# A change to a kernel

A Trainium2 kernel in raw Bass. Each change is traced through the code before it is run; then its result is given, and at the end why.

## The inputs

From the reference program:

~~~python
D_MODEL = 1024
BATCH = 1
SEQ = 256
DEPTH = 2
GRID_W = 64
CTX_LEN = 256
HEAD_DIM = 64
ROPE_THETA = 10000.0
Q_BLOCK = 128
MLA_HEADS = 8
MLA_Q_RANK = 256
MLA_KV_RANK = 128
MLA_NOPE = 64
MLA_ROPE = 32
MLA_V = 64
SWA_HEADS = 8
SWA_KV_HEADS = 2
SWA_GROUP = SWA_HEADS // SWA_KV_HEADS
WINDOW = 128
DIFF_HEADS = D_MODEL // (2 * HEAD_DIM)
D_FF = 2816
ALPHA = (2 * DEPTH) ** 0.25
BETA = (8 * DEPTH) ** -0.25
LN_EPS = 1e-5
RMS_EPS = 1e-6
NEG_INF = -1e30
N_EVEN = (DEPTH + 1) // 2
N_ODD = DEPTH // 2
EVEN_Q_SIZES = (MLA_Q_RANK, SWA_HEADS * HEAD_DIM)
EVEN_KV_SIZES = (MLA_KV_RANK, MLA_ROPE, SWA_KV_HEADS * HEAD_DIM, SWA_KV_HEADS * HEAD_DIM)
EVEN_Q_COLS = sum(EVEN_Q_SIZES)
EVEN_IN = EVEN_Q_COLS + sum(EVEN_KV_SIZES)
EVEN_OUT = MLA_HEADS * MLA_V + SWA_HEADS * HEAD_DIM
DIFF_QK_COLS = DIFF_HEADS * 2 * HEAD_DIM
ODD_IN = 3 * DIFF_QK_COLS
ODD_OUT = DIFF_HEADS * 2 * HEAD_DIM
DEPTH_2 = 1
D_MIX = 2 * D_MODEL
D_SSD = D_MIX // 2
D_SC = D_MIX - D_SSD
CHUNK = 128
def setup_inputs(seed=0):
    out = dict(first_inputs(seed))
    for name, value in second_inputs(seed + 1).items():
        if name != "x":
            out[name + "_2"] = value
    return out
def setup_inputs(seed=0):
    import zlib
    import numpy as np
    out = dict(_drawn_inputs(seed))
    spreads = {}
    factors = {'b_mod': 4.126,
     'ffn_conv_b': 6.977,
     'mla_q_norm': 8.0,
     'mla_w_qb': 3.184,
     'mla_kv_norm': 8.0,
     'swa_sink': 8.0,
     'diff_lam_q1': 3.116,
     'diff_lam_k2': 5.614,
     'diff_subln_g': 35.689,
     'sc_norm_2': 3.288,
     'norm_ffn_2': 2.896,
     'router_group_b_2': 33.216,
     'router_expert_b_2': 3.875,
     'norm_final_2': 22.785}
    for name, (base, spread) in spreads.items():
        noise = np.random.default_rng([zlib.crc32(name.encode()), seed]).standard_normal(out[name].shape)
        drawn = base * np.exp(spread * noise) if base else spread * noise
        out[name] = __import__('jax').numpy.asarray(drawn.astype(out[name].dtype))
    for name, factor in factors.items():
        out[name] = (out[name] * factor).astype(out[name].dtype)
    return out
~~~

## The kernel

This version passes the check below. Parts that the changes do not touch are left out, as marked.

~~~python
import math
from contextlib import ExitStack, nullcontext
import numpy as np
import concourse.bass as bass
from concourse import mybir
F32 = mybir.dt.float32
F32R = mybir.dt.float32r
ALU = mybir.AluOpType
ACT = mybir.ActivationFunctionType
AX = mybir.AxisListType
D = 1024
F = 2816
NF = F // 128
S = 256
# ... lines 15 to 38 left out
    at, n = {}, 0
# ... lines 40 to 48 left out
        at[name] = (n, cols)
# ... lines 50 to 52 left out
    at, n = {}, 0
# ... lines 54 to 59 left out
        at[name] = (n, cols)
# ... lines 61 to 82 left out
    at, n = const_layout()
# ... lines 84 to 123 left out
RAW = ("qb", "kvb", "mod", "modc", "eg", "eu", "ed")
FIRST_TILES = ((0, 128, "kept.qa", 0), (128, 128, "kept.qa", 1), (256, 128, "kept.kv"), (320, 96, "kept.kr"),
               (416, 128, "kept.ks"), (544, 128, "kept.vs"))
FIRST = 672
def chunk_plan():
# ... lines 129 to 137 left out
    p += [(("kvb", 0), 768)]
    for half in range(2):
        p += [(("qb", half), 768)] + [(("kvb", 1), 256)] * half
# ... lines 141 to 154 left out
        up = [(("eu", x, i), 2048) for i in range(2) for x in (e, partner(e))] if e < NP else []
# ... lines 156 to 159 left out
def ffn_plan(l):
    p = []
    for half in range(2):
        for i in range(HALF):
            f = HALF * half + i
            p.append((("gu", l, f), 2048))
# ... lines 166 to 183 left out
def host_chunk(x, key):
# ... lines 185 to 203 left out
    if kind == "kvb":
# ... lines 205 to 211 left out
    if kind == "gu":
# ... lines 213 to 251 left out
    at, n = vec_layout()
# ... lines 253 to 289 left out
    def up(self, name, *key):
        signal = name.split(".")[0]
        assert self.home.setdefault(signal, self.engine) == self.engine, name
        n = self.count[signal] = self.count.get(signal, 0) + 1
        assert self.value.setdefault((name,) + key, n) == n, (name, key)
        return (self.final[signal] if self.final else None), 1
    def at(self, name, *key):
        if not self.final:
            return None, 1
        return self.final[name.split(".")[0]], self.value[(name,) + key]
# ... lines 300 to 321 left out
def build(nc, wts, xin, meta, vecs, conds, csts, gains, out):
# ... lines 323 to 325 left out
    index = {key: n for n, (key, _) in enumerate(plan)}
    with ExitStack() as ctx:
        sb = lambda name, shape: ctx.enter_context(nc.sbuf_tensor(name, shape, F32))
        sem = lambda name: ctx.enter_context(nc.semaphore(name))
        X = sb("X", [128, 8, 512])
# ... lines 331 to 346 left out
        arena = sb("arena", [128, ARENA])
# ... lines 348 to 373 left out
        up, at = marks.up, marks.at
# ... lines 375 to 378 left out
        def B(*key):
            return ps[:, banks.of[key], :]
# ... lines 381 to 434 left out
        def act_high(e, n, ahead=3):
            for i in range(high_at[0], min(n + ahead, len(plan))):
                high_at[0] = i + 1
                if whole[i]:
                    continue
                e.wait_ge(*landed(i))
                if turn[i] >= SPLITS:
                    e.wait_ge(*at("used", chunk_of_turn[turn[i] - SPLITS]))
                e.activation(split_parts(i)[0], raw(i), ACT.Copy).then_inc(*up("high", i))
        def dve_low(e, n, ahead=2):
            short = plan[n][0][:2] == ("gu", 0) and plan[n][0][2] and n + 1 < len(plan) and plan[n + 1][0][0] == "mod"
# ... lines 446 to 452 left out
        def weights(e, n):
            if whole[n]:
                e.wait_ge(*landed(n))
                return raw(n)
            e.wait_ge(*at("low", n))
            return split_parts(n)
# ... lines 459 to 473 left out
        def four_tiles(e, cs, o, x, names, arrive, high=None):
            w = weights(e, cs[0])
# ... lines 476 to 500 left out
        def pe_mod(e, l, c):
            g, k, steps = mod_step(l, c)
            n = index["mod", l, c]
            w = weights(e, n)
# ... lines 505 to 523 left out
        def act_mod(e, l, c, ahead=3):
            g, k, steps = mod_step(l, c)
            n = index["mod", l, c]
            act_high(e, n, ahead)
            if k == steps - 1:
# ... lines 529 to 531 left out
                e.activation(mrow[:, :], B("mod", l, g), ACT.Copy).then_inc(*up("mrow", l, g))
# ... lines 533 to 568 left out
        def pe_block_mod(e, f):
            n = index["modc", f]
            w = weights(e, n)
# ... lines 572 to 578 left out
        def act_block_mod(e, f):
# ... lines 580 to 582 left out
            e.activation(mrow[:, 256 * (f % 2):256 * (f % 2) + 256], B("modc", f)[:, 0:256],
                         ACT.Copy).then_inc(*up("mrow", "block", f))
# ... lines 585 to 651 left out
        def pe_norm(e, N, between=(), warm=None):
# ... lines 653 to 659 left out
            if warm is not None:
                weights(e, warm)
# ... lines 662 to 667 left out
        def act_shift(e, N):
            e.wait_ge(*at("moments.shift_sums", N.tag))
            e.activation(N.SH, B("shift_sums", N.tag)[:, 0:N.q], ACT.Copy).then_inc(*up("shift_row", N.tag))
# ... lines 671 to 755 left out
        def act_norm(e, N, y, full=True):
# ... lines 757 to 759 left out
            if tag in ROOT_FIRST:
                c = index["dout", 3]
                act_high(e, c, next_pair(c))
# ... lines 763 to 766 left out
            for j in range(8):
# ... lines 768 to 776 left out
                e.activation(H[0][:, j, :], hb, ACT.Copy).then_inc(*up("norm_high", tag, j))
# ... lines 778 to 819 left out
        def pe_out_pair(e, key, src, arrive, n, tag):
            c = index[key + (0,)]
            bs = [bank(e, "out", key, m) for m in range(2)]
            two_tiles(e, c, weights(e, c), [ps[:, b, 0:n] for b in bs], src, key + (0,), True, (arrive,))
# ... lines 824 to 826 left out
        def pe_out(e, key, nk, src, arrive, n, mt_per, l, tag, mean=True, pair=False, between=()):
# ... lines 828 to 830 left out
            for i in range(1 if pair else 0, 8 // mt_per):
                c = index[key + (i,)]
                w = weights(e, c)
# ... lines 834 to 866 left out
        def act_out(e, key, mt_per, tag=None):
            for i in range(8 // mt_per):
                c = index[key + (i,)]
                if tag == "n11" and i == 6:
                    act_high(e, c, index["win", 1] + 1 - c)
                elif i < 8 // mt_per - 1 or tag not in ROOT_FIRST:
                    act_high(e, c, next_pair(c) if tag and i == 8 // mt_per - 1 or (tag, i) == ("n10", 1) else 3)
                if tag:
                    for j in range(i * mt_per, i * mt_per + mt_per):
                        act_out_sums(e, NORMS[tag], j)
                        if tag == "n10" and j == 2:
                            act_high(e, c, index["gu", 1, 0] + 1 - c)
# ... lines 879 to 916 left out
                    if j == 2 and tag in NORMS:
                        dve_shift(e, NORMS[tag], nxt)
        def ffn_parts(n):
            h2 = lambda a: PARTS[:, a * HALF * 512:a * HALF * 512 + HALF * n].rearrange("p (a b) -> p a b", a=HALF)
            return h2(0), h2(1)
        class Ffn:
            def __init__(self, l, n, arrive, tag):
                area(2 * HALF * 512)
                self.l, self.n, self.arrive, self.tag = l, n, arrive, tag
                self.T, self.SG = area(3, n), area(3, n)
        def pe_ffn(e, F_):
            l, n = F_.l, F_.n
            H = parts(8, n)
            for half in range(2):
                if half == 0:
                    bs = [(bank(e, "gate", l, f), bank(e, "up", l, f)) for f in range(2)]
                    if l:
                        pe_warm(e, bs[0][0], 2, split_parts(index["gu", l, 0])[0])
                    four_tiles(e, [index["gu", l, f] for f in range(2)], [[ps[:, b, 0:n] for b in bf] for bf in bs], H,
                               [("gu", l, f) for f in range(2)], ("norm_low", F_.arrive), ("norm_high", F_.arrive))
                for i in range(HALF):
                    f = HALF * half + i
                    if f < 2:
                        bg, bu = bs[f]
                    else:
                        c = index["gu", l, f]
                        w = weights(e, c)
                        bg, bu = bank(e, "gate", l, f), bank(e, "up", l, f)
                        two_tiles(e, c, w, (ps[:, bg, 0:n], ps[:, bu, 0:n]), H, ("gu", l, f), False)
                    banks.give(bg, "conv", l, f, 1)
                    banks.give(bu, "gated", l, f)
                    for m in MODS_OF.get(f, ()) if l == 0 else ():
                        pe_mod(e, 1, m)
                    if l and f == HALF + 4:
                        pe_joint_sums(e)
                pe_mod_end(e)
                pe_out(e, ("down", l, half), HALF, ffn_parts(n), lambda k: ("part_low", l, HALF * half + k), n, 1, l, F_.tag,
                       half == 1)
        def through(l, f):
            return index["gu", l, f + 2] + 1 - index["gu", l, f]
        def act_ffn(e, F_, put_off):
            l, n = F_.l, F_.n
            H2 = ffn_parts(n)
            for half in range(2):
                for i in range(HALF):
                    f = HALF * half + i
                    z = f % 3
                    c = index["gu", l, f]
                    if l == 0 or i == 0:
                        act_high(e, c, through(l, f) if f < 2 else 4 if f in MODS_OF else 3)
                    e.wait_ge(*at("tile", "gu", l, f))
                    if f >= 3:
# ... lines 969 to 980 stand in the diff
                    e.activation(H2[0][:, i, :], F_.SG[:, z, :], ACT.Copy).then_inc(*up("part_high", l, f))
                    if put_off:
                        put_off.pop(0)()
                    for m in MODS_OF.get(f, ()) if l == 0 else ():
                        act_mod(e, 1, m)
                act_out(e, ("down", l, half), 1, F_.tag if half else None)
        def dve_ffn(e, F_, gt_from, fold_next=None):
            l, n = F_.l, F_.n
            H2 = ffn_parts(n)
            nh = n // 256
            for half in range(2):
                for i in range(HALF):
                    f = HALF * half + i
                    z = f % 3
                    c = index["gu", l, f]
                    g3 = B("gate", l, f)[:, 0:n].rearrange("p (s t) -> p s t", s=nh)
                    t3 = F_.T[:, z, :].rearrange("p (s t) -> p s t", s=nh)
                    if l == 0 or i == 0:
                        dve_low(e, c, through(l, f) if f < 2 else 2)
                    e.wait_ge(*at("middle", l, f))
                    e.scalar_tensor_tensor(out=t3[:, :, 1:256], in0=g3[:, :, 0:255], scalar=V(f"cw{l}", f),
                                           in1=t3[:, :, 1:256], op0=ALU.mult, op1=ALU.add).then_inc(*up("conv", l, f, 0))
                    e.wait_ge(*at("conv", l, f, 0))
                    e.scalar_tensor_tensor(out=t3[:, :, 0:255], in0=g3[:, :, 1:256], scalar=V(f"cw{l}", 44 + f),
                                           in1=t3[:, :, 0:255], op0=ALU.mult, op1=ALU.add).then_inc(*up("conv", l, f, 1))
                    if l and i < HALF - 1:
                        dve_low(e, c, 3)
                    e.wait_ge(*at("silu", l, f))
                    e.wait_ge(*at("used", c))
                    e.tensor_tensor(F_.SG[:, z, :], F_.SG[:, z, :], B("up", l, f)[:, 0:n],
                                    ALU.mult).then_inc(*up("gated", l, f))
                    if l and f == 0:
                        dve_low(e, c, index["gu", 1, 3] + 1 - c)
                    e.wait_ge(*at("part_high", l, f))
                    e.tensor_tensor(H2[1][:, i, :], F_.SG[:, z, :], H2[0][:, i, :].bitcast(F32),
                                    ALU.subtract).then_inc(*up("part_low", l, f))
                    if l and i == HALF - 1:
                        dve_low(e, c, 3)
                    for m in MODS_OF.get(f, ()) if l == 0 else ():
                        dve_mod(e, 1, m)
                    if l and f == HALF + 2:
                        dve_joint_sums(e)
                    if l and f == HALF + 6:
                        dve_joint_copy(e)
                dve_mod_end(e)
                if half and fold_next:
                    dve_fold(e, *fold_next)
                key = ("down", l, half)
                dve_out(e, key, n, 1, l, 40, F_.tag if half else key,
                        ("y", ("down", l, 0)) if half else ("residual", gt_from))
        TMP0 = [None]
        turned_keys = []
# ... lines 1033 to 1050 left out
        QN, QM, KM, VM = area(2, 512), area(4, 512), area(4, 512), area(4, 512)
# ... lines 1052 to 1070 left out
        Qd = X[:, :, 256:512]
# ... lines 1072 to 1093 left out
        def pe_inputs(e):
            e.wait_ge(*at("cond"))
            pe_block_mod(e, 0)
            w = weights(e, index["abk", 0])
# ... lines 1098 to 1101 left out
            for k in range(8):
                c = index["abk", k // 2]
                w = weights(e, c)
# ... lines 1105 to 1141 left out
        def pe_tiles(e, c, tiles, ends=True, n=512, halfway=None):
            w = weights(e, c)
# ... lines 1144 to 1152 left out
        def act_keep(e, dst, m, name, done, n=512):
            e.wait_ge(*done)
            e.activation(dst, B(*name)[0:m, 0:n], ACT.Copy).then_inc(*up(*name))
# ... lines 1156 to 1175 left out
        def act_first_block(e, j):
# ... lines 1177 to 1184 left out
            e.activation(HP[0][:, j, :], HT[:, j % 3, :], ACT.Copy).then_inc(*up("h_high", j))
        def act_inputs(e):
            e.wait_ge(*COND)
            e.activation(scond[:, :], cond[:, 0:46], ACT.Silu).then_inc(*up("cond"))
            act_high(e, index["abk", 0], 1)
            act_block_mod(e, 0)
            for j in range(8):
# ... lines 1192 to 1194 left out
                if j % 2 == 0 and j < 6:
                    act_high(e, index["abk", j // 2 + 1], 1)
                if j == 6:
                    act_high(e, index["abq", 0], 1)
# ... lines 1199 to 1205 left out
            act_keep(e, KS[:, :], 128, ("kept.ks",), done[4])
# ... lines 1207 to 1209 left out
            act_high(e, c[1], 1)
# ... lines 1211 to 1215 left out
            for j in range(8):
                e.activation(X[:, j, :], X[:, j, :], ACT.Copy, scale=ALPHA).then_inc(*up("residual", "x", j))
            act_keep(e, QS[:, 1, :], 128, ("kept.qs", 1), at("used", c[0]))
            e.wait_ge(*at("turned.vs"))
            e.activation(VS, B("turned.vs").rearrange("p (c m) -> p c m", c=4), ACT.Copy).then_inc(*up("vs_tokens"))
# ... lines 1221 to 1237 left out
        def dve_inputs(e):
            dve_low(e, index["abk", 0], 1)
            for j in range(8):
                dve_first_block(e, j)
                if j % 2 and j < 7:
                    dve_low(e, index["abk", j // 2 + 1], 1)
            c = [index["abq", i] for i in range(2)]
            dve_low(e, c[0], 1)
            dve_low(e, c[1], 1)
            e.wait_ge(*VEC)
            e.wait_ge(*CST)
            dve_rms(e, "kept.qa", 2, RS[:, :], lambda m: QA[:, m, :], "qnorm", lambda m: QN[:, m, :])
            dve_rms(e, "kept.kv", 1, HT[:, 2, :], lambda m: KV[:, :], "kvnorm", lambda m: KV[:, :])
            dve_rope(e, ("kept.ks",), KS, 128, "cos128", "sin128", TMPA)
            dve_rope(e, ("kept.kr",), KR, 96, "cos96", "sin96", TMPA)
            e.wait_ge(*at("rope", "kept.kr"))
            for h in range(4):
                e.tensor_copy(KM[64:96, h, :], KR[64:96, :]).then_inc(*up("rope.key", h))
            for i in range(8, 12):
                dve_mod(e, 0, i)
            dve_mod_end(e)
        def pe_keys(e, w, i, h):
            b = bank(e, "keys", h)
            e.matmul(ps[:, b, :], w[:, 64 * i:64 * i + 128], KV[:, :], start=True, stop=True).then_inc(*up("key_tile", h))
            banks.give(b, "keys", h + 1)
        def act_keys(e, h):
            e.wait_ge(*at("key_tile", h))
            for s in range(2):
                e.activation(KM[0:64, (h + s) % 4, :], B("keys", h)[64 * s:64 * s + 64, :],
                             ACT.Copy).then_inc(*up("keys", h + s))
        def pe_queries(e, w, i, h):
            b = bank(e, "queries", h)
            for k in range(2):
                t = e.matmul(ps[0:96, b, :], w[:, 384 * k + 96 * i:384 * k + 96 * i + 96], QN[:, k, :], start=k == 0,
                             stop=k == 1)
            t.then_inc(*up("query_tile", h))
            banks.give(b, "queries", h)
        def act_queries(e, h):
            e.wait_ge(*at("query_tile", h))
            e.activation(QM[0:96, h % 4, :], B("queries", h)[0:96, :], ACT.Copy).then_inc(*up("queries", h))
        def dve_queries(e, h):
            dve_rope(e, ("qm", h), QM[:, h % 4, :], 96, "cos96", "sin96", TMPA, ("queries", h))
        PREPARED_AT = {0: 2, 1: 3, 3: 4, 4: 5, 6: 6, 7: 7}
        ROPED_AT = {step + 1: h for step, h in PREPARED_AT.items()}
        def turned_at(i):
            return (21, 22) if i == 23 else (23,) if i == 24 else (i - 2,) if 2 <= i < 23 else ()
        WINDOW_ROPED_AT = {6: 0, 9: 1, 10: 2, 11: 3}
        MODS_AT = {(9 if i < 9 else 13) + i: 12 + i for i in range(12)}
        def pe_prepare(e, h):
            pe_queries(e, weights(e, index["qb", h // 4]), h % 4, h)
            if h % 2 == 0:
                pe_keys(e, weights(e, index["kvb", h // 4]), h % 4, h)
        def act_prepare(e, h):
# ... lines 1291 to 1304 stand in the diff
                    pe_scores(e, i)
                if i in PREPARED_AT:
                    pe_prepare(e, PREPARED_AT[i])
                if i in MODS_AT and i > 20:
                    pe_mod(e, 0, MODS_AT[i])
                if 0 <= i - 3:
                    pe_values(e, i - 3)
                if i in MODS_AT and i <= 20:
                    pe_mod(e, 0, MODS_AT[i])
                for j in turned_at(i):
# ... lines 1315 to 1327 stand in the diff
                    act_scores(e, i)
                if i in PREPARED_AT:
                    act_prepare(e, PREPARED_AT[i])
                if 0 <= i - 4:
                    act_values_high(e, i - 4)
                for j in turned_at(i)[:1]:
                    act_turn(e, j)
                if 0 <= i - 3 < len(UNITS):
                    act_values(e, i - 3)
                for j in turned_at(i)[1:]:
                    act_turn(e, j)
                if i in MODS_AT:
                    act_mod(e, 0, MODS_AT[i])
        def dve_heads(e):
            for h in range(2):
                dve_queries(e, h)
            dve_low(e, index["qb", 1])
            for i in range(len(UNITS) + 4):
                if 0 <= i - 2 < len(UNITS):
                    dve_share(e, i - 2)
                if i in ROPED_AT and ROPED_AT[i] % 2:
                    dve_queries(e, ROPED_AT[i])
                if i < len(UNITS):
                    dve_scores(e, i)
                if 0 <= i - 4:
                    dve_values(e, i - 4)
                if i in ROPED_AT and ROPED_AT[i] % 2 == 0:
                    dve_queries(e, ROPED_AT[i])
                if i in WINDOW_ROPED_AT:
                    m = WINDOW_ROPED_AT[i]
                    dve_rope(e, ("kept.qs", m), QS[:, m, :], 128, "cos128", "sin128", TMPA)
                if i in MODS_AT and i <= 20:
                    dve_mod(e, 0, MODS_AT[i])
                for j in turned_at(i):
                    dve_turn(e, j)
                if i in MODS_AT and i > 20:
                    dve_mod(e, 0, MODS_AT[i])
                if 0 <= i - 4:
                    dve_values_low(e, i - 4)
            dve_low(e, index["kvb", 1])
            dve_mod_end(e)
        UNITS = [(kind, p, lat, qt) for kind, pairs in (("mla", range(0, 8, 2)), ("swa", range(4))) for p in pairs
                 for lat, qt in ((1, 0), (1, 1), (0, 0))]
        def heads(unit):
            kind, p = unit[:2]
            return (p, p + 1) if kind == "mla" else (p, p + 4)
        def out_tile(unit):
            return unit[1] // 2 if unit[0] == "mla" else 4 + unit[1]
        def columns(rows, j):
            n = 2 if UNITS[j][2] else 4
            return rows[:, 4 * (j % 4):4 * (j % 4) + n]
        def column(rows, j, s, q):
# ... lines 1380 to 1446 left out
            e.wait_ge(*at("max.shift", j))
            for s in range(2):
                if j >= 3:
                    e.wait_ge(*at("turned_p", j - 3, s))
                elif z == 2 and s == 0:
                    e.wait_ge(*at("rope.key", 3))
                for q in range(query_tiles(j)):
                    t = e.activation(PA3[z][s][:, n * q:n * q + n], B("scores", j, s)[:, n * q:n * q + n], ACT.Exp,
                                     bias=column(nm, j, s, q), scale=sc, accum_out=column(sm, j, s, q))
                t.then_inc(*up("exp", j, s))
            if kind == "swa":
                e.activation(columns(es, j), columns(es, j), ACT.Exp).then_inc(*up("exp", j, 2))
        def dve_share(e, j):
            c = columns(sm, j)
            if UNITS[j][0] == "swa":
                e.wait_ge(*at("exp", j, 2))
                e.tensor_tensor(c, c, columns(es, j), ALU.add).then_inc(*up("weighed.sum", j))
                e.wait_ge(*at("weighed.sum", j))
            else:
                e.wait_ge(*at("exp", j, 1))
            e.reciprocal(columns(rv, j), c).then_inc(*up("weighed.share", j))
        def act_share(e, j):
            e.wait_ge(*at("weighed.share", j))
            if j >= 2:
                e.wait_ge(*at("values", j - 2))
            for q in range(query_tiles(j)):
                t = e.activation(WIDE[j % 2][q].rearrange("p (s m) -> p s m", s=2),
                                 both_heads(rv, j, q).unsqueeze(2).to_broadcast([128, 2, 64]), ACT.Copy)
            t.then_inc(*up("exp.share", j))
        def pe_turn(e, j):
            lat = UNITS[j][2]
            for s in range(2):
                b = bank(e, "turned_p", j, s)
                e.wait_ge(*at("exp", j, s))
                for x in range(4):
                    c = 128 * x if lat else 256 * (x % 2) + 128 * (x // 2)
                    t = e.transpose(ps[:, b, 128 * x:128 * x + 128], PA3[j % 3][s][:, c:c + 128], ident)
                t.then_inc(*up("turned_p", j, s))
                banks.give(b, "p_act" if s else "p_dve", j)
        def dve_turn(e, j):
            e.wait_ge(*at("turned_p", j, 0))
            if j >= 2:
                e.wait_ge(*at("values", j - 2))
            e.tensor_copy(PTA[:, j % 2, 0, :], B("turned_p", j, 0)).then_inc(*up("p_dve", j))
        def act_turn(e, j):
            e.wait_ge(*at("turned_p", j, 1))
            if j >= 2:
                e.wait_ge(*at("values", j - 2))
            e.activation(PTA[:, j % 2, 1, :], B("turned_p", j, 1), ACT.Copy).then_inc(*up("p_act", j))
        def pe_values(e, j):
            kind, p, lat, qt = UNITS[j]
            ot = out_tile(UNITS[j])
            b = banks.of["o", ot, lat]
            e.wait_ge(*at("p_dve", j))
            e.wait_ge(*at("p_act", j))
            nk, nq = (4, 128) if lat else (2, 256)
            for kt in range(nk):
                vt = kt if lat else kt + 2
                for s, h in enumerate(heads(UNITS[j])):
                    v = VM[:, vt, 64 * h:64 * h + 64] if kind == "mla" else VS[:, vt, 64 * s:64 * s + 64]
                    t = e.matmul(ps[64 * s:64 * s + 64, b, 128 * qt:128 * qt + nq], v,
                                 PTA[:, j % 2, s, nq * kt:nq * kt + nq], start=kt == 0, stop=kt == nk - 1)
            t.then_inc(*up("values", j))
            if not lat or qt:
                banks.give(b, "o_unit", ot, lat)
        def pe_share(e, j):
            kind, p, lat, qt = UNITS[j]
            ot = out_tile(UNITS[j])
            b = banks.of["o", ot, lat] if lat and qt else bank(e, "o", ot, lat)
            e.wait_ge(*at("exp.share", j))
            for q in range(query_tiles(j)):
                c = 256 + 128 * (qt + q)
                e.transpose(ps[:, b, c:c + 128], WIDE[j % 2][q], ident)
        def last_of_tile(j):
            return not UNITS[j][2] or UNITS[j][3]
        def out_block(part, j):
            q0 = 0 if UNITS[j][2] else 256
            return HP[part][:, out_tile(UNITS[j]), q0:q0 + 256]
        def out_key(j):
            return out_tile(UNITS[j]), UNITS[j][2]
        def act_values(e, j):
            if last_of_tile(j):
                before = [x for x in range(j) if last_of_tile(x)]
                if before:
                    e.wait_ge(*at("o_low", *out_key(before[-1])))
                e.wait_ge(*at("values", j))
                e.activation(OT, B("o", *out_key(j))[:, 0:256], ACT.Copy).then_inc(*up("o_copy", j))
        def dve_values(e, j):
            if last_of_tile(j):
                e.wait_ge(*at("o_copy", j))
                e.tensor_tensor(OT, OT, B("o", *out_key(j))[:, 256:512], ALU.mult).then_inc(*up("o_unit", *out_key(j)))
        def act_values_high(e, j):
            if last_of_tile(j):
                e.wait_ge(*at("o_unit", *out_key(j)))
                e.activation(out_block(0, j), OT, ACT.Copy).then_inc(*up("o_high", j))
        def dve_values_low(e, j):
            if last_of_tile(j):
                e.wait_ge(*at("o_high", j))
                e.tensor_tensor(out_block(1, j), OT, out_block(0, j).bitcast(F32),
                                ALU.subtract).then_inc(*up("o_low", *out_key(j)))
        def pe_diff_inputs(e):
            b = [[bank(e, "kept.kd", 2 * i + m) for m in range(2)] for i in range(2)]
            four_tiles(e, [index["din", 4 + i] for i in range(2)], [[ps[:, x, :] for x in bi] for bi in b], HP,
                       [("kept.kd", 0), ("kept.kd", 2)], ("norm_low", "n01"), ("norm_high", "n01"))
            for h in range(4):
                banks.give(b[h // 2][h % 2], "kept.kd", h)
            pe_mod_end(e)
            for i in range(2, 4):
                c = index["din", 4 + i]
# ... lines 1556 to 1558 left out
            for i in range(4):
                n = index["din", 8 + i]
                w = weights(e, n)
# ... lines 1562 to 1582 left out
        def act_diff_inputs(e):
            put_off = [lambda j=j: act_residual(e, N01, X, j, 256) for j in range(8)]
            act_high(e, index["din", 4])
            for i in range(4):
                c = index["din", 4 + i]
                if i != 1:
                    act_high(e, c)
# ... lines 1590 to 1596 left out
            for i in range(4):
                n = index["din", 8 + i]
                act_high(e, n)
                for c in range(0, 4, 2):
                    e.wait_ge(*(at("used", n) if c else at("tile", "vd", i)))
                    e.activation(Vd[:, c:c + 2, 256 * i:256 * i + 256], B("vd", i, c).rearrange("p (c n) -> p c n", c=2),
                                 ACT.Copy).then_inc(*up("vd", i, c))
            for i in range(4):
                c = index["din", i]
                act_high(e, c)
                for m in range(2):
                    h = 2 * i + m
                    act_keep(e, Qd[:, h, :], 128, ("kept.qd", h), at("used", c) if m else at("tile", "kept.qd", h), 256)
# ... lines 1610 to 1616 left out
            act_high(e, index["dout", 0], 2)
        def dve_diff_inputs(e):
# ... lines 1619 to 1627 left out
            for i in range(4):
# ... lines 1629 to 1637 left out
                for m in range(2):
                    if i or m:
                        rope("kept.qd", Qd, 2 * i + m - 1)
            dve_diff_scale(e, 1)
            dve_diff_scores(e, 2)
            dve_rope(e, ("kept.qd", 7), Qd[:, 7, :], 128, "cos128", "sin128", TMPD, tm=SQ1)
# ... lines 1644 to 1685 left out
                t.then_inc(*up("spread", h))
                banks.give(b, "od_unit", h)
        def act_diff(e):
            act_diff_turn(e, 1)
            act_diff_scores(e, 3)
            act_diff_values(e, 0)
            for i in range(4, 7):
                act_diff_scores(e, i)
                act_diff_turn(e, i - 2)
                act_diff_values(e, i - 3)
            act_diff_scores(e, 7, (0,))
            act_diff_turn(e, 5)
            act_diff_scores(e, 7, (1,))
            act_diff_turn(e, 6)
            act_diff_values(e, 4)
            act_diff_values(e, 5)
            e.activation(small[:, 127:128], EPS6, ACT.Sqrt)
            act_diff_values(e, 6)
            act_head_root(e, 0)
            act_diff_turn(e, 7)
            act_diff_values(e, 7)
            act_head_root(e, 1)
            for h in range(8):
                e.wait_ge(*at("od_unit", h))
                e.activation(OD[0][:, h, :], Qd[:, h, :], ACT.Copy).then_inc(*up("od_high", h))
        def act_diff_turn(e, j):
            if j >= 2:
                e.wait_ge(*at("diff_values", j - 2))
            for qt in range(2):
                e.wait_ge(*at("diff_turned", j, qt))
                e.activation(*diff_turned(j, qt), ACT.Copy).then_inc(*up("diff_p", j, qt))
        def part_of(rows, part):
            return rows[:, :, HEADS[part][0]:HEADS[part][-1] + 1]
        def head_sums(part):
            return part_of(B("head_sums", part)[:, 0:16].rearrange("p (q h) -> p q h", q=2), part)
        def dve_head_limit(e, part):
            w, z = part_of(weight, part), part_of(share[:, 0, :, :], part)
            e.scalar_tensor_tensor(out=w, in0=z, scalar=1e-6, in1=z, op0=ALU.mult,
                                   op1=ALU.mult).then_inc(*up("diff_weighed.limit", part))
            e.wait_ge(*at("head_sum", HEADS[part][-1]))
            e.wait_ge(*at("diff_weighed.limit", part))
            e.tensor_tensor(w, w, head_sums(part), ALU.add).then_inc(*up("diff_weighed.square", part))
        def act_head_root(e, part):
            w = part_of(weight, part)
            e.wait_ge(*at("diff_weighed.square", part))
            e.activation(w, w, ACT.Sqrt).then_inc(*up("root.head", part))
        def dve_head_weight(e, part):
            w = part_of(weight, part)
            e.wait_ge(*at("root.head", part))
            e.reciprocal(w, w).then_inc(*up("diff_weighed.head", part))
        def dve_diff(e):
            e.tensor_scalar(sg, V("subln"), 1.0 - LAM_INIT, None, ALU.mult).then_inc(*up("diff_weighed.gain"))
# ... lines 1738 to 1749 stand in the diff
                    dve_low(e, index["dout", 1], 1)
            for h in range(9):
                if h < 8:
                    if h == 1:
                        dve_head_limit(e, 1)
                    if h == 2:
                        dve_head_weight(e, 1)
                    e.wait_ge(*at("spread", h))
                    e.scalar_tensor_tensor(out=Qd[:, h, :], in0=Qd[:, h, :], scalar=sg, in1=B("spread", h)[:, 0:256],
                                           op0=ALU.mult, op1=ALU.mult).then_inc(*up("od_unit", h))
                if h:
# ... lines 1761 to 1766 stand in the diff
                for a in range(2):
                    b = bank(e, "diff_scores", j, 2 * qt + a)
                    e.matmul(ps[:, b, :], Qd[64 * a:64 * a + 64, j, 128 * qt:128 * qt + 128], Kd[64 * a:64 * a + 64, j, :],
                             start=True, stop=True).then_inc(*up("diff_scores", j, 2 * qt + a))
                    banks.give(b, "diff_exp", j, 2 * qt + a)
        def dve_diff_scores(e, j):
            c0 = 4 * (j % 3)
            for i in range(4):
                e.wait_ge(*at("diff_scores", j, i))
                e.tensor_reduce(mx[:, c0 + i:c0 + i + 1], B("diff_scores", j, i), AX.X,
                                ALU.max).then_inc(*up("diff_max", j, i))
            e.wait_ge(*at("diff_max", j, 3))
            e.tensor_scalar(nm[:, c0:c0 + 4], mx[:, c0:c0 + 4], -0.125, None, ALU.mult).then_inc(*up("diff_max.shift", j))
        def act_diff_scores(e, j, qts=(0, 1)):
            c0, z = 4 * (j % 3), j % 3
            e.wait_ge(*at("diff_max.shift", j))
            for qt in qts:
                for a in range(2):
                    i = 2 * qt + a
                    if j >= 3:
                        e.wait_ge(*at("diff_turned", j - 3, qt))
                    e.activation(P3[z][:, qt, :] if a else PAD[:, z, qt, :], B("diff_scores", j, i), ACT.Exp,
                                 bias=nm[:, c0 + i:c0 + i + 1], scale=0.125,
                                 accum_out=share[:, a, qt, j:j + 1]).then_inc(*up("diff_exp", j, i))
        def dve_diff_scale(e, j):
            z = j % 3
            r, c = rv[:, 2 * z:2 * z + 2], es[:, 2 * z:2 * z + 2]
            e.wait_ge(*at("diff_exp", j, 3))
            e.reciprocal(r, share[:, 1, :, j]).then_inc(*up("diff_weighed.share", j, 0))
            e.wait_ge(*at("diff_weighed.share", j, 0))
            e.wait_ge(*at("lam"))
            e.scalar_tensor_tensor(out=c, in0=r, scalar=lm[:, 5:6], in1=share[:, 0, :, j], op0=ALU.mult,
                                   op1=ALU.mult).then_inc(*up("diff_weighed.share", j, 1))
            e.wait_ge(*at("diff_weighed.share", j, 1))
            for qt in range(2):
                e.scalar_tensor_tensor(out=PAD[:, z, qt, :], in0=P3[z][:, qt, :], scalar=c[:, qt:qt + 1],
                                       in1=PAD[:, z, qt, :], op0=ALU.mult, op1=ALU.add).then_inc(*up("diff_weighed", j, qt))
        def pe_diff_turn(e, j):
            for qt in range(2):
                b = bank(e, "diff_turned", j, qt)
                e.wait_ge(*at("diff_weighed", j, qt))
                for kt in range(4):
                    t = e.transpose(ps[:, b, 128 * kt:128 * kt + 128], PAD[:, j % 3, qt, 128 * kt:128 * kt + 128], ident)
                t.then_inc(*up("diff_turned", j, qt))
                banks.give(b, "diff_p", j, qt)
        def diff_turned(j, qt):
            return PTD[:, j % 2, :, 128 * qt:128 * qt + 128], B("diff_turned", j, qt).rearrange("p (a q) -> p a q", a=4)
        def pe_diff_values(e, h):
            b = bank(e, "od", h)
            e.wait_ge(*at("diff_p", h, 1))
            for kt in range(4):
                t = e.matmul(ps[:, b, 0:256], Vd[:, kt, 128 * h:128 * h + 128], PTD[:, h % 2, kt, :], start=kt == 0,
                             stop=kt == 3)
            t.then_inc(*up("diff_values", h))
            banks.give(b, "od", h)
# ... lines 1822 to 1831 left out
        def act_diff_values(e, h):
            e.wait_ge(*at("od", h))
            if h:
                e.wait_ge(*at("head_sum", h - 1))
            e.activation(SQ1, Qd[:, h, :], ACT.Square).then_inc(*up("diff_exp.square", h))
# ... lines 1837 to 1943 left out
        def pe_win(e):
# ... lines 1945 to 1950 left out
            for i in range(12):
                c = index["win", i]
                if i > 1:
                    weights(e, c)
# ... lines 1955 to 1967 left out
        def act_win(e):
# ... lines 1969 to 1980 left out
            e.activation(R[:, :, 0:16], MT.rearrange("p (a b) -> p a b", a=8), ACT.Copy).then_inc(*up("joined"))
            for j in range(4, 6):
                act_joined(e, j)
            for j in range(8):
                e.wait_ge(*at("normed", "mix", j))
                e.activation(YP[0][:, j, :], UB[:, j, :], ACT.Copy).then_inc(*up("u_high", j))
                if j < 2:
                    act_joined(e, j + 6)
            for i in range(12):
                act_high(e, index["win", i])
# ... lines 1991 to 2071 left out
        def act_sc_tile(e, f):
            x, part = divmod(f, 3)
            if part == 0:
                e.wait_ge(*win_done(24 + f))
                e.activation(YC[:, x, :], B("win", 24 + f)[:, LATENT], ACT.Copy).then_inc(*up("sc_gate.kept", x))
            elif part == 1:
# ... lines 2078 to 2080 left out
                e.activation(CG[:, x % 2, 14:NT], B("win", 24 + f)[:, 14:NT], ACT.Copy).then_inc(*up("sc_gate", x))
# ... lines 2082 to 2140 left out
        def act_sc_norm(e, first, last):
            for x in range(first, last + 1):
                e.wait_ge(*at("sc_unit", x))
                e.activation(YCP[0][:, x, :], YC[:, x, :], ACT.Copy).then_inc(*up("yc_high", x))
# ... lines 2145 to 2342 left out
        def pe_second_half(e):
            for i in range(12):
                c = index["win", 12 + i]
                weights(e, c)
# ... lines 2347 to 2354 left out
        def act_second_half(e):
            act_high(e, index["win", 12])
            act_win_tiles(e, (22, 23))
            for i in range(12):
# ... lines 2359 to 2364 left out
                if i < 11:
                    act_high(e, index["win", 13 + i])
# ... lines 2367 to 2385 left out
        def act_last_tiles(e):
# ... lines 2387 to 2389 left out
            act_high(e, index["wout", 1, 0])
# ... lines 2391 to 2407 left out
        def pe_wout(e):
            early = [(m, k) for k in range(6) for m in range(2)]
            late = [(m, k) for m in range(2) for k in (6, 7)]
            for i in range(4):
                weights(e, index["wout", 1, i])
# ... lines 2413 to 2434 left out
            for i in range(4):
                weights(e, index["wout", 0, i])
# ... lines 2437 to 2471 left out
        def act_turned(e, g):
# ... lines 2473 to 2478 left out
            for c in range(2):
                e.activation(UT[0][:, c, group_columns(c, g)], turned(c, g), ACT.Copy).then_inc(*up("gathered_act.high", c, g))
            for c in range(2):
                e.activation(RT[:, c, group_columns(c, g)], turned(c, g), ACT.Copy).then_inc(*up("gathered_act.kept", c, g))
# ... lines 2483 to 2500 left out
        def act_wout(e):
            act_last_tiles(e)
            for i in range(3):
                act_high(e, (index["wout", 1, 1], index["wout", 1, 2], index["wout", 1, 3])[i])
                for x in range(2 * i, 2 * i + 2 if i < 2 else 8):
                    e.wait_ge(*at("ys_unit", x))
                    e.activation(YSP[0][:, x, :], YS[:, x, :], ACT.Copy).then_inc(*up("ys_high", x))
            for i in range(4):
                act_high(e, index["wout", 0, i])
# ... lines 2510 to 2726 left out
        def act_xg(e, q):
            for j in (0, 2):
                e.wait_ge(*at("gather", q, j))
                for i in range(2):
                    t = e.activation(XG[:, 1 - q % 2, 2 * j + i, :], B("gather", q, j)[:, 256 * i:256 * i + 256], ACT.Copy,
# ... lines 2732 to 2739 left out
        def pe_slot_weights(e, q):
            b = bank(e, "gather.weights", q)
# ... lines 2742 to 2746 left out
            t.then_inc(*up("gather.weights", q))
            banks.give(b, "gathered_dve.weights", q)
# ... lines 2749 to 2756 left out
        def dve_slot_weights(e, q):
            e.wait_ge(*at("gather.weights", q))
            e.tensor_copy(CW[:, 2 * q:2 * q + 2, :], B("gather.weights", q)[:, 0:4].rearrange("p (a b) -> p a b", a=2)).then_inc(*up("gathered_dve.weights", q))
            e.wait_ge(*at("gathered_dve.weights", q))
            e.tensor_tensor(CR[:, 2 * q:2 * q + 2], CW[:, 2 * q:2 * q + 2, 0], CW[:, 2 * q:2 * q + 2, 1],
                            ALU.mult).then_inc(*up("gathered_dve.scales", q))
        def act_pt(e, p):
# ... lines 2764 to 2766 left out
            e.activation(PT[:, p % 4, :], B("gather.turn", p)[:, 0:NL], ACT.Copy).then_inc(*up("gathered_act.pt", p))
# ... lines 2768 to 2794 left out
        def act_other(e, kind, p, i):
# ... lines 2796 to 2802 left out
            if (kind, p, i) in LAST:
                e.wait_ge(*at("used.pair", q - 2))
                for n in range(2):
                    e.wait_ge(*half_of_last[2 * i + n])
                    e.activation(OTHER[q % 2][:, 1024 * n:1024 * n + 1024], m[:, bass.ds(v + a + 1024 * n, 1024)],
                                 ACT.Copy).then_inc(*up("other", q, n))
# ... lines 2809 to 2812 left out
            e.activation(OTHER[q % 2], m[:, bass.ds(v + a, SLOT)], ACT.Copy).then_inc(*up("other", q))
# ... lines 2814 to 2915 left out
        def act_silu(e, p):
# ... lines 2917 to 2919 left out
            if p % 2 == 0:
                e.wait_ge(*at("gathered_dve.weights", p // 2))
            e.activation(SGE, B("eg", p), ACT.Silu, scale=CW[:, p, 1:2]).then_inc(*up("expert_silu", p))
        def act_y(e, p):
            if p:
                e.wait_ge(*at("scatter", p - 1, 3))
            for n in range(2):
                e.wait_ge(*(at("tile", "ey") if p == NP - 1 and n == 0 else at("used.pair", chunk_step("ed", p, 1))))
                e.activation(Y[0][:, 512 * n:512 * n + 512], B("ey", p, n), ACT.Copy).then_inc(*up("y_high", p, n))
# ... lines 2929 to 3127 left out
        def act_last_norm(e):
# ... lines 3129 to 3136 left out
            for n in range(2):
                e.wait_ge(*at("gathered_dve.gained", n, 1))
                o = LAST_OUT[:, 1, 512 * n:512 * n + 512]
                e.activation(o, o, ACT.Copy, scale=last_rstd[:, 1:2]).then_inc(*up("root.out", n))
# ... lines 3141 to 3159 left out
        def tensor_program(e):
            pe_inputs(e)
            pe_heads(e)
# ... lines 3163 to 3225 left out
        whole_free = {("kvb", 0): ("key_tile", 2), ("qb", 0): ("query_tile", 3), ("qb", 1): ("query_tile", 7),
                      ("kvb", 1): ("key_tile", 6)}
# ... lines 3228 to 3232 left out
        def beside_free(c):
            if c in MODS_FIRST:
                return at("o_low", *out_key(len(UNITS) - 1))
            if c in MODS_LAST:
                return at("used", index["gu", 0, NF - 1])
            if c in MODS_DIFF:
                return at("used", index["din", 3]) if c < MODS_DIFF[2] else at("diff_scores", 7, 3)
            return at("used", index["mod", 1, c - 4]) if c < MODS_LATE[2] else at("diff_values", 7)
# ... lines 3241 to 3323 left out
        for engine, program in (("PE", tensor_program), ("ACT", scalar_program), ("DVE", vector_program),
                                ("SP", sync_program), ("POOL", pool_program)):
# ... lines 3326 to 3342 left out
            run("PE", tensor_program, e)
# ... lines 3344 to 3368 left out
~~~

## The check

Each version is built for the chip and then run in the instruction-level simulator with its race detector on. The run must end, and the outputs must be finite and agree with the reference within bounds. A version can fail by a data race, a semaphore race, a deadlock, NaN or inf, wrong values, a read of memory that it has not written, or a refusal by the build. The simulator fills memory that was never written with NaN and refuses most reads of bytes that still belong to an earlier tile. The race detector takes semaphore waits and drains, with what follows from them, as order. Queue order serves between TensorE's matmuls and transposes, except in the row-tile case below; on another engine it does not order a compute instruction's write after an earlier compute instruction's read, whatever the distance. It also counts as data races, when nothing orders them, two engines on one PSUM bank and 32-partition quadrant, reads included; two matmuls from different row tiles of one tiling mode into one bank and quadrant; and two Pool instructions in which different Q7 cores both read or both write the same 16 partitions, the cores being counted from each operand's start partition. A wait on an engine's compute instruction covers its earlier compute instructions. Most reads of SBUF or PSUM bytes last written under another tensor's name are refused, padding included.

## Change 1, to the kernel above

~~~diff
--- before.py
+++ after.py
@@ -969,12 +969,14 @@
                         e.wait_ge(*at("silu", l, f - 3))
                     e.activation(F_.T[:, z, :], B("gate", l, f)[:, 0:n], ACT.Identity, scale=V(f"cw{l}", 22 + f),
                                  bias=V(f"cb{l}", f)).then_inc(*up("middle", l, f))
+                    if l and f == 0:
+                        act_high(e, c, index["gu", 1, 3] + 1 - c)
                     e.wait_ge(*at("conv", l, f, 1))
                     if f >= 3:
                         e.wait_ge(*at("part_low", l, f - 3))
                     e.activation(F_.SG[:, z, :], F_.T[:, z, :], ACT.Silu).then_inc(*up("silu", l, f))
-                    if l:
-                        act_high(e, c, 4 if f else index["gu", 1, 3] + 1 - c)
+                    if l and f:
+                        act_high(e, c, 4)
                     e.wait_ge(*at("gated", l, f))
                     if half and i == 0:
                         e.wait_ge(*at("used", index["down", l, 0, 7]))
@@ -1291,14 +1293,22 @@
             act_queries(e, h)
             if h % 2 == 0:
                 act_keys(e, h)
-        def pe_heads(e):
-            w = weights(e, index["kvb", 0])
-            for k in range(4):
+        def pe_value_tiles(e, w, ks):
+            for k in ks:
                 b = bank(e, "vm", k)
                 e.matmul(ps[:, b, :], KV[:, 128 * k:128 * k + 128], w[:, 256:768], start=True,
                          stop=True).then_inc(*up("vm_tile", k))
                 banks.give(b, "vm", k)
+        def act_value_tiles(e, ks):
+            for k in ks:
+                e.wait_ge(*at("vm_tile", k))
+                e.activation(VM[:, k, :], B("vm", k), ACT.Copy).then_inc(*up("vm", k))
+        def pe_heads(e):
+            w = weights(e, index["kvb", 0])
+            pe_value_tiles(e, w, (0, 1))
             for i in range(len(UNITS) + 3):
+                if i == 3:
+                    pe_value_tiles(e, w, (2, 3))
                 if 0 <= i - 3:
                     pe_share(e, i - 3)
                 if i < len(UNITS):
@@ -1315,13 +1325,13 @@
                     pe_turn(e, j)
             pe_mod_end(e)
         def act_heads(e):
-            for k in range(4):
-                e.wait_ge(*at("vm_tile", k))
-                e.activation(VM[:, k, :], B("vm", k), ACT.Copy).then_inc(*up("vm", k))
+            act_value_tiles(e, (0, 1))
             act_high(e, index["qb", 0])
             act_high(e, index["qb", 1])
             act_high(e, index["kvb", 1])
             for i in range(len(UNITS) + 4):
+                if i == 3:
+                    act_value_tiles(e, (2, 3))
                 if 0 <= i - 2 < len(UNITS):
                     act_share(e, i - 2)
                 if i < len(UNITS):
@@ -1738,12 +1748,14 @@
             for i in range(3, 11):
                 if 1 < i - 2 < 8:
                     dve_diff_scale(e, i - 2)
+                if i == 3:
+                    dve_od(e, 0)
                 if i < 8:
                     dve_diff_scores(e, i)
                 elif i == 8:
                     dve_low(e, index["dout", 0], 1)
-                e.wait_ge(*at("diff_values", i - 3))
-                e.tensor_copy(Qd[:, i - 3, :], B("od", i - 3)[:, 0:256]).then_inc(*up("od", i - 3))
+                if i > 3:
+                    dve_od(e, i - 3)
                 if i == 9:
                     dve_head_limit(e, 0)
                     dve_head_weight(e, 0)
@@ -1761,6 +1773,9 @@
                     e.wait_ge(*at("od_high", h - 1))
                     e.tensor_tensor(OD[1][:, h - 1, :], Qd[:, h - 1, :], OD[0][:, h - 1, :].bitcast(F32),
                                     ALU.subtract).then_inc(*up("od_low", h - 1))
+        def dve_od(e, h):
+            e.wait_ge(*at("diff_values", h))
+            e.tensor_copy(Qd[:, h, :], B("od", h)[:, 0:256]).then_inc(*up("od", h))
         def pe_diff_scores(e, j):
             e.wait_ge(*at("rope", "kept.qd", j))
             for qt in range(2):
~~~

### Trace

1. The hunks, in order.
 - act_ffn, l=1, f=0: `act_high` through gu 1,3 moves from after the silu to after `middle`.
 - New `pe_value_tiles` and `act_value_tiles`: the four value tiles (weights chunk kvb 0, cols 256:768, banks "vm", destination VM[:, k, :]) split. Tiles 0,1 stay before the loop, and 2,3 go to the head of step i=3 on both PE and ACT.
 - dve_diff: the copy of od 0 moves ahead of `dve_diff_scores(e, 3)`.
 - New `dve_od`, same wait and same copy.

2. act_ffn. Does the early `act_high` wait for something that needs this ACT queue to go on? For l=1, f=0, `through(1, 0)` is index gu 1,2 + 1 - c, so chunks 0..2 are already converted. The new call adds gu 1,3. Its waits are `landed(i)` and "used" of the chunk SPLITS turns back. If that is gu 1,0, its "used" comes from PE's `four_tiles`, which needs the parts and the norm halves, not silu 0. ACT has also just passed "tile" of gu 1,0. The arrival depends on the raw ring, whose size is left out. DVE's low parts through gu 1,2 precede its waits on middle 0, so they do not depend on this call. For f>0 the call keeps its place with 4. Nothing printed forms a cycle.

3. dve_diff. At i=3 DVE formerly ran scores 3 and then waited on diff_values 0. Now diff_values 0 comes first. It needs `diff_p, 0, 1`, an ACT turn of head 0, which `act_diff` does not contain (it starts at turn 1), so it lies in an earlier part. ACT's `act_diff_scores(e, 3)` waits for the shift of 3, which now follows od 0. Could PE need exp 3 before values 0? Scores 3 take four banks, turn 1 takes two and od 0 one, seven of eight, if PE puts all of them ahead. PE turn 1 needs diff_weighed 1, made in `dve_diff_inputs` by `dve_diff_scale(e, 1)`. The PE order of this part is left out, and the printed lines show no cycle.
 Bytes of Qd[:, 0, :]: the copy overwrites head 0's queries. PE's score matmuls of head 0 must be over, and diff_values 0 comes later on PE. Same writer and same name as before.

4. dve_od for heads 1..7: i=4..10 call `dve_od(e, i - 3)`, and i=3 calls `dve_od(e, 0)` once. Eight copies with "od" counted 1..8, order unchanged. The source is PSUM on VectorE and the output fp32 in SBUF, which is legal.

5. Value tiles, counts. `vm_tile` and `vm` each still rise four times in order 0,1,2,3. Both engines put tiles 2,3 at the head of i=3. Can ACT stall there? It waits on vm_tile 2, which PE issues at its i=3 after step 2. PE's step 2 needs score banks and exp 0, which ACT did in steps 0..2. DVE's turn 0 is in its own step 2. No cycle.

6. Value tiles, the weight bytes. `w` is kvb 0, listed in `whole_free`, so it is read raw from its landing slot. The slot's release is `("kvb", 0): ("key_tile", 2)`, and the diff does not touch that line. When is key_tile 2 raised? `PREPARED_AT = {0: 2, ...}`, so at i=0 `pe_prepare(e, 2)` runs `pe_keys(e, ..., 2, 2)`, which raises `up("key_tile", 2)`. Before the change all four value matmuls preceded it on PE, so the wait covered them. Now tiles 0,1 precede it, while tiles 2,3 are issued at i=3, after scores 1,2,3's predecessors and turn 0. A DMA that refills this slot after key_tile 2 is not ordered after those reads of w[:, 256:768]. Which chunk takes the slot, and its other waits, are left out (3228 to 3232 and the sync program). Still, the printed release point now lies before the last reader.

7. Value tiles, the destination. Who reads VM[:, 2] and VM[:, 3]? At i=3 PE runs `pe_values(e, 0)`. Unit 0 is ("mla", 0, 1, 0), lat=1, so nk=4 and vt=kt=0..3, and tiles 2 and 3 are read. Its waits are `at("p_dve", 0)` and `at("p_act", 0)`. `turned_at(2) = (0,)`, so ACT raises p_act 0 at its step 2, in `act_turn(e, 0)`. ACT writes VM[:, 2] and VM[:, 3] at the head of step 3, after that. Before the change the VM copies stood ahead of the loop and p_act 0 covered them. Now it covers only 0 and 1.

8. Does another PE wait between cover vm 3? PE's i=3 order is value tiles 2,3; share 0; scores 3; prepare 4; values 0. `pe_share(e, 0)` waits exp.share 0, raised at ACT step 2, before the copies. Scores 3 use heads 2,3, whose keys and queries ACT produced at steps 0 and 1. Prepare 4 shows no wait but the banks. A bank wait would help if one of these took a bank given back by "vm", 3. Between stand one o bank, two score banks, one query bank and one key bank, five in all. With eight banks, two used for vm and one still held by `pe_mod`, five others remain, so a longest-free choice never needs the vm pair. The allocator itself is left out, so this is likely rather than proved. Values 0 has no wait of its own on "vm".

9. Form of the failure. ACT takes the two copies as soon as the matmuls end, while PE still has transposes, scores and key/query tiles to run, so the bytes have probably landed in time. The outcome would then be an unordered write and read of VM rather than NaN. The refill of kvb 0's slot is likewise an unordered DMA write against PE reads. TensorE queue order does not help across engines.

10. Weighing. The FFN and diff moves close on the printed lines as far as they go. The split value tiles break two orders that position alone supplied: the slot release at key_tile 2, and p_act 0 as cover for VM. Either is reported as a data race. An unwritten read of VM is the lesser possibility, and a pass would need hidden bank and sync waits to close both. The forecast is a data race.

Verdict before the run: it fails with a data race (chance of passing: 10 in 100).

### Result

The version failed with a data race.

~~~text
RaceCondition: Single-core race (core 0)
READ(arena) without proper synchronization with prior op WRITE(arena) which is Activation instruction #77, but this READ is only synchronized with Activation instructions through #76.
Prior Instruction I-881 : ACT Activation wait:S[vm_tile]>=3 out=[dt.float32@arena_set+9728:[[16800, 128], [1, 512]]] in=[dt.float32@ps_set+1024:[[4096, 128], [1, 512]], 0, 1, 0] func=ActivationFunctionType.Copy  update:S[vm]++1
Current Instruction I-7723 :  PE Matmult out=[dt.float32@ps_set+2048:[[4096, 64], [1, 128]]] in=[dt.float32@arena_set+14080:[[16800, 128], [1, 128]], dt.float32@arena_set+9728:[[16800, 128], [1, 64]]] start_tensor_calc=False stop_tensor_calc=False tile_size=(128, 64) tile_position=(0, 0) 
~~~

## Trying a fix

Step 7 found this: I-881 is ACT's copy of value tile 2 (`vm_tile` >= 3), read by PE's I-7723 with cover through #76 only. `pe_values` must wait for `vm`, 3. Step 6's early slot release at `key_tile`, 2 may be the same slip; if so, it must follow `vm_tile`, 3.

~~~diff
--- before.py
+++ after.py
@@ -1510,4 +1510,6 @@
             e.wait_ge(*at("p_dve", j))
             e.wait_ge(*at("p_act", j))
+            if j == 0:
+                e.wait_ge(*at("vm", 3))
             nk, nq = (4, 128) if lat else (2, 256)
             for kt in range(nk):
@@ -3239,5 +3241,5 @@
             dve_last_norm(e)
         offs = np.cumsum([0] + [128 * c for _, c in plan])
-        whole_free = {("kvb", 0): ("key_tile", 2), ("qb", 0): ("query_tile", 3), ("qb", 1): ("query_tile", 7),
+        whole_free = {("kvb", 0): ("vm_tile", 3), ("qb", 0): ("query_tile", 3), ("qb", 1): ("query_tile", 7),
                       ("kvb", 1): ("key_tile", 6)}
         def slot_free(m):
~~~

`vm`, 3 covers both late copies before any value matmul, and ACT makes them without needing values 0. `vm_tile`, 3 follows `key_tile`, 2 on PE, so it covers every reader of kvb 0. The new risk is a deadlock if something before PE's step 3 needs the slot's refill; the failed run got past those tiles without a race on the slot, so that is unlikely. Hidden bank order in the diff part remains a risk. Chance of passing: 80 in 100.

The patched version passed the check.

The run confirms that `vm`, 3 cures the reported race and that the later release brings no deadlock; nothing was run on a chip. The failed run still had the earlier release, so its getting past those tiles was no evidence against that deadlock. Every move of the change stays. The `whole_free` hunk was not run alone. The cause's "it must follow `vm_tile`, 3" is unproven: the slot's refill and its other waits stand in left-out lines. That hunk may add order beyond need and gives up an earlier release.

## Why change 1 failed

A wait on an engine's compute instruction covers its earlier compute instructions, as the check states, and no later ones. Before the change all four copies stood ahead of the loop, so the wait on p_act 0 covered them. The Trainium skill's architecture page calls unsynced concurrent access by independent engines a real hazard, so a chip could read stale VM; how often is not run.

The trace in hindsight. The forecast was right, by the right cause. Step 7 decided it, and step 8 left only the bank allocator open; the message closes that doubt.

False, step 8: "Prepare 4 shows no wait but the banks". It calls `weights(e, index["qb", 1])` and `weights(e, index["kvb", 1])`, and `weights` waits on `landed(n)` or on "low". The message shows that neither covers ACT's copy of tile 2.

Too strong, steps 9 and 10: the refill of kvb 0's slot is "likewise an unordered DMA write against PE reads", and "Either is reported as a data race". Only the VM race was reported. Whether the refill was unordered rests on left-out lines, and the patched version moves the release together with the VM wait, so its pass does not decide it.

Step 3's PE order and step 8's bank choice also rested on left-out lines. Step 9's timing was a guess. The patched version, which keeps every move, bears out steps 2 to 5 in the simulator.

To carry over. When copies on one engine are moved later in its queue, list each reader on another engine and check that some wait ahead of it, direct or through another engine, reaches the moved copy itself or a compute instruction or drain behind it in that queue; here p_act 0 came before vm 2 and 3.
